# A change to a kernel

A Trainium2 kernel in raw Bass. Each change is traced through the code before it is run; then its result is given, and at the end why.

## The inputs

From the reference program:

~~~python
D_MODEL = 1024
BATCH = 1
SEQ = 256
DEPTH = 2
N_MIXERS = 2
N_A = (DEPTH + 1) // 2
N_B = DEPTH // 2
D_FF = 2816
LRU_WIDTH = D_MODEL
LRU_HEADS = 16
LRU_HEAD_DIM = LRU_WIDTH // LRU_HEADS
LRU_C = 8.0
CONV_WIDTH = 4
SG_WIDTH = D_MODEL
SG_HEADS = 8
SG_HEAD_DIM = SG_WIDTH // SG_HEADS
CHUNK = 128
NORM_EPS = 1e-6
N_META = 16
ATT_HEAD_DIM = 64
ATT_HEADS = D_MODEL // ATT_HEAD_DIM
ATT_KV_HEADS = ATT_HEADS // 8
ATT_WIDTH = ATT_HEADS * ATT_HEAD_DIM
ATT_KV_WIDTH = ATT_KV_HEADS * ATT_HEAD_DIM
WINDOW = 128
ATT_BLOCK = 128
ROT_DIM = ATT_HEAD_DIM // 4
ROPE_THETA = 500000.0
M_HEADS = 4
M_V_DIM = D_MODEL // M_HEADS
M_QK_DIM = M_V_DIM // 2
M_WIDTH = M_HEADS * M_V_DIM
M_QK_WIDTH = M_HEADS * M_QK_DIM
CHUNK_2 = 64
CONV_K = 4
MIX_WIDTH = ATT_WIDTH + M_WIDTH
SPLIT_SIZES = (ATT_WIDTH, ATT_KV_WIDTH, ATT_KV_WIDTH, ATT_WIDTH,
               M_QK_WIDTH, M_QK_WIDTH, M_WIDTH, M_HEADS, M_HEADS, M_WIDTH, M_WIDTH)
IN_WIDTH = sum(SPLIT_SIZES)
EPS = 1e-6
def setup_inputs(seed=0):
    out = dict(first_inputs(seed))
    for name, value in second_inputs(seed + 1).items():
        if name != "x":
            out[name + "_2"] = value
    return out
def setup_inputs(seed=0):
    import zlib
    import numpy as np
    out = dict(_drawn_inputs(seed))
    spreads = {}
    factors = {'rec_gate_a_b': 8.0,
     'rec_gate_x_b': 8.0,
     'sg_v_norm': 3.509,
     'norm_g_2': 8.0,
     'attn_q_norm_g_2': 8.0,
     'attn_k_norm_g_2': 8.0,
     'attn_sink_2': 8.0,
     'mlstm_conv_b_2': 46.096,
     'mlstm_b_i_2': 64.0,
     'mlstm_out_norm_g_2': 8.0}
    for name, (base, spread) in spreads.items():
        noise = np.random.default_rng([zlib.crc32(name.encode()), seed]).standard_normal(out[name].shape)
        drawn = base * np.exp(spread * noise) if base else spread * noise
        out[name] = __import__('jax').numpy.asarray(drawn.astype(out[name].dtype))
    for name, factor in factors.items():
        out[name] = (out[name] * factor).astype(out[name].dtype)
    return out
~~~

## The kernel

This version passes the check below. Parts that the changes do not touch are left out, as marked.

~~~python
import numpy as np
import concourse.bass as bass
from concourse import mybir
from contextlib import ExitStack
P = 128
D = 1024
NC8 = D // P
SEQ = 256
META = 16
L = META + SEQ
FF = 2816
NF = FF // P
DEPTH = 2
KU = 4
CU = 256
RING = 4
# ... lines 17 to 78 left out
    for _n, _k in _rows:
        PAR[_n] = (_t, _r, _k)
        _r += _k
def plan():
    units, pairs, phases = [], [], {}
    def phase(name, src, layer, rows, cols):
        ub, pb = len(units), len(pairs)
        for c0 in cols:
            ks = []
            k = 0
            while k < rows:
                n = min(KU, rows - k) if rows - k != 6 else 3
                ks.append((k, n))
                k += n
            pairs.append([(len(units) + j, k0, n) for j, (k0, n) in enumerate(ks)])
            units.extend((src, layer, k0, n, c0) for k0, n in ks)
        phases[name] = (ub, pb, len(cols))
    wide = range(0, D, CU)
    for l in range(DEPTH):
        for f in (1, 2):
            gate_up = [c + s * FF for c in range(0, FF, CU) for s in (0, 1)]
            phase(f"in{l}{f}", f"ffn{f}_w_in", l, NC8, gate_up)
            phase(f"out{l}{f}", f"ffn{f}_w_out", l, NF, wide)
            if f == 1:
                m = ("rec", "sg")[l]
                phase(m + "_b", m + "_w_in", 0, NC8, [D + c for c in wide])
                phase(m + "_a", m + "_w_in", 0, NC8, wide)
                phase(m + "_out", m + "_w_out", 0, NC8, wide)
    for l in range(DEPTH):
        for n, c in (("kv", [C_KV]), ("mif", [C_MIF]), ("aq", [C_AQ + c for c in wide]),
                     ("mqk", [C_MQK + c for c in wide]), ("mv", [C_MV + c for c in wide]),
                     ("mo", [C_MO + c for c in wide]), ("ag", [C_AG + c for c in wide]),
                     ("mg", [C_MG + c for c in wide])):
            phase(f"{n}{l}", "w_in_2", l, NC8, c)
        phase(f"proj{l}", "w_out_2", l, 2 * NC8, wide)
    return units, pairs, phases
UNITS, PAIRS, PHASES = plan()
STREAM = ("kv", "mif", "aq", "mqk", "mv", "mo", "ag", "mg")
STREAM_UNITS = sum(2 * PHASES[n + "0"][2] for n in STREAM)
ITEMS = [(g, hd) for g in range(2) for hd in [None, *range(8 * g, 8 * g + 8)]]
VISITS = {u: [] for u in range(STREAM_UNITS)}
for _c in range(9):
    VISITS[5 if _c == 0 else 7 + 2 * ((_c - 1) // 2)].append(("turn", _c))
VISITS[14].append(("rs", 0))
VISITS[15].append(("rt", 0))
VISITS[16].append(("rt", 1))
VISITS[17].append(("kx", 0))
for _c in range(6):
    VISITS[14 + 2 * (_c // 2)].append(("silu", _c))
DOUBLE = (22, 26, 30, 32)
for _v, _u in enumerate(sorted([*range(18, 35), *DOUBLE])):
    VISITS[_u].append(("att", _v))
assert _v == len(ITEMS) + 2
VISITS[24].append(("silu", 6))
VISITS[25].append(("silu", 7))
for _c in range(8):
    VISITS[23 + _c].append(("mvt", _c))
for _h in range(M_H):
    for _s, _at in enumerate((34, 36, 37, 39)):
# ... lines 138 to 143 stand in the diff
                attn_q_norm_g_2, attn_k_norm_g_2, attn_sink_2, mlstm_conv_w_2, mlstm_conv_b_2, mlstm_b_i_2,
                mlstm_b_f_2, mlstm_out_norm_g_2, w_out_2, out):
    fp32, fp32r = mybir.dt.float32, mybir.dt.float32r
    ALU, ACT = mybir.AluOpType, mybir.ActivationFunctionType
    MUL, ADD, SUB, MAX, MIN = ALU.mult, ALU.add, ALU.subtract, ALU.max, ALU.min
    dram = dict(ffn1_w_in=ffn1_w_in, ffn1_w_out=ffn1_w_out, ffn2_w_in=ffn2_w_in, ffn2_w_out=ffn2_w_out,
                rec_w_in=rec_w_in, rec_w_out=rec_w_out, sg_w_in=sg_w_in, sg_w_out=sg_w_out, w_in_2=w_in_2,
                w_out_2=w_out_2)
    NU = len(UNITS)
    with ExitStack() as ctx:
        def sb(name, shape, dt=fp32):
            return ctx.enter_context(nc.sbuf_tensor(name, shape, dt))
        def sem(name):
            return ctx.enter_context(nc.semaphore(name))
        ctx.enter_context(nc.allow_non_contiguous_dma(reason="gate columns and biases of a few elements"))
        raw = sb("raw", [P, RING, KU, CU])
        w_hi = sb("w_hi", [P, RING, KU, CU], fp32r)
        w_lo = sb("w_lo", [P, RING, KU, CU], fp32r)
        h = sb("h", [P, NC8, L])
        x_hi = sb("x_hi", [P, NC8 * L], fp32r)
        x_lo = sb("x_lo", [P, NC8 * L], fp32r)
        y_hi = sb("y_hi", [P, NF * SEQ], fp32r)
        y_lo = sb("y_lo", [P, NF * SEQ], fp32r)
        con = sb("con", [P, CONST_ALL])
        ones = sb("ones", [P, P])
        par_rows = sb("par_rows", [P, 2, P])
        par = sb("par", [P, 2, P])
        rstd = sb("rstd", [P, L])
        rms = sb("rms", [P, L])
        sumsq = sb("sumsq", [P, L])
        sq = sb("sq", [P, L])
        epsc = sb("epsc", [P, 1])
        root_of_eps = sb("root_of_eps", [P, 1])
        work = sb("work", [P, WORK_SLOTS * L])
        pre = sb("pre", [P, 2, L + 3])
        bank = [ctx.enter_context(nc.psum_tensor(f"bank{i}", [P, 512], fp32)) for i in range(8)]
        def cst(name, rows=P):
            return con[0:rows, CONST_AT[name]:CONST_AT[name] + CONST_W[name]]
        ident, tri = cst("ident"), cst("tri")
        def pcol(name, k, rows=P):
            t, r, _ = PAR[name]
            return par[0:rows, t, r + k:r + k + 1]
        at = [0]
        def region(slots, width=L):
            o = at[0]
            at[0] += slots * width
            assert at[0] <= WORK_SLOTS * L, at[0]
            return work[:, o:o + slots * width].rearrange("p (c n) -> p c n", n=width)
        ffn_t, ffn_s, ffn_r, ffn_h = (region(2, SEQ) for _ in range(4))
        mixer_at = at[0]
        rec_t, rec_s = (work[:, o * SEQ:(o + 4) * SEQ].rearrange("p (c n) -> p c n", n=SEQ) for o in (0, 4))
        rec_y, rec_x, rec_a, rec_g = (region(NC8, SEQ) for _ in range(4))
        rec_p = region(NC8, SEQ + 3)
        blocks_a, blocks_x = region(NC8, P), region(NC8, P)
        decay = region(12, NC8)
        ws_raw, ws_t, bs_all = region(NC8, P), region(NC8, P), region(NC8, P)
        at[0] = mixer_at
        sg_u, sg_v, sg_s = (region(NC8, SEQ) for _ in range(3))
        v_tok = region(2, D)
        sg_r = region(8, 2)
        at[0] = 0
        q = region(NC8)
        qk_at = at[0]
        qk = region(NC8)
        k_att, k_swap, v_att = region(1)[:, 0], region(1)[:, 0], region(1)[:, 0]
        mv = region(NC8)
        mvt = region(3, D)
        prob = region(2, AW)
        score = region(2, MW)
        norm_at = at[0]
        norms = region(4, NT * NR)
        pt = region(2, AW)
        own_at = at[0]
        va_z = region(3, VZ)
        q_tail = region(2, P)
        cos_g = region(2)
        rot_g = region(2, P)
        qsq = score[:, :, 0:L]
        qc, qs = pt[:, :, 0:L], prob[:, :, 0:L]
        r_t = region(1)[:, 0]
        att_s = region(12, 4)
        g_row = region(6)
        g_tok = region(3, 8)
        den_s = region(8, 4)
        s_b = work[:, own_at:own_at + L]
        diag = work[:, own_at + L:own_at + L + 3 * P].rearrange("p (c n) -> p c n", n=P)
        k_up = cos_g
        m_arg, m_pt = score[:, 0, :], score[:, 1, :]
        pt_at = norm_at - MW
        def wide_qk(c, a):
            return work[:, qk_at + c * L + a:qk_at + c * L + a + FULL]
        def wide_pt(at_):
            return work[:, pt_at + at_:pt_at + at_ + FULL]
        n_sq = pt[:, :, 0:L]
        gate_x, gate_t = prob[:, :, 0:L], region(2)
        exp_b, m_b = gate_t[:, 0, :], gate_t[:, 1, :]
        g_x2 = cos_g
        sinks = sb("sinks", [P, DEPTH * ATT_H])
        sink_tail = sb("sink_tail", [P, 2 * DEPTH])
        neg_sinks = sb("neg_sinks", [P, DEPTH * ATT_H])
        neg_tail = sb("neg_tail", [P, 2 * DEPTH])
        gbias = sb("gbias", [4, 2 * DEPTH])
        xrow = work[:, 0:3 * D].rearrange("p (t n) -> p t n", n=D)
        orow = work[:, 0:2 * D].rearrange("p (t n) -> p t n", n=D)
# ... lines 248 to 253 stand in the diff
        act_hi = sem("act_hi")
        act_ready = sem("act_ready")
        act_new = sem("act_new")
        silu_done, gate_scaled = sem("silu_done"), sem("gate_scaled")
        meta_loaded, meta_t, meta_read, padded = (sem(n) for n in ("meta_loaded", "meta_t", "meta_read", "padded"))
        par_loaded, con_loaded, x_loaded, blk_loaded, sg_loaded, first_par = (
            sem(n) for n in ("par_loaded", "con_loaded", "x_loaded", "blk_loaded", "sg_loaded", "first_par"))
        ones_set, zero_set, cleared = sem("ones_set"), sem("zero_set"), sem("cleared")
        par_t, par_ready, xt_done, xt_read = sem("par_t"), sem("par_ready"), sem("xt_done"), sem("xt_read")
        sq_done, last_sq, sum_done, rms_done = sem("sq_done"), sem("last_sq"), sem("sum_done"), sem("rms_done")
        pool_ch, dch, ach = sem("pool_ch"), sem("dch"), sem("ach")
        final_new, fin_sq, fin_sum = sem("final_new"), sem("fin_sq"), sem("fin_sum")
        decay_e, decay_v = sem("decay_e"), sem("decay_v")
        conv_new, gates_mm, gates_sig, gated_in, ax_new, a2_new, mult2, mult_new = (
            sem(n) for n in ("conv_new", "gates_mm", "gates_sig", "gated_in", "ax_new", "a2_new", "mult2", "mult_new"))
        rec_gelu, rec_bx, scanned = sem("rec_gelu"), sem("rec_bx"), sem("scanned")
        sg_gelu, sg_sqs, sg_sum, sg_rms = sem("sg_gelu"), sem("sg_sqs"), sem("sg_sum"), sem("sg_rms")
        ws_tr, ws_read, vt_tr, vt_read, sg_mm, sg_read = (
            sem(n) for n in ("ws_tr", "ws_read", "vt_tr", "vt_read", "sg_mm", "sg_read"))
        cos_ready, qsq_new, qc_new, turn_mm, q_ready = (
            sem(n) for n in ("cos_ready", "qsq_new", "qc_new", "turn_mm", "q_ready"))
        rs_new, rt_mm, rt_read, k_ready, tail_new = (
            sem(n) for n in ("rs_new", "rt_mm", "rt_read", "k_ready", "tail_new"))
        kx_mm, kx_read, k_swapped = sem("kx_mm"), sem("kx_read"), sem("k_swapped")
        s_mm, s_max, s_exp, s_rec, s_prob0, s_prob = (
            sem(n) for n in ("s_mm", "s_max", "s_exp", "s_rec", "s_prob0", "s_prob"))
        s_tr, s_pt, s_pv, s_out = sem("s_tr"), sem("s_pt"), sem("s_pv"), sem("s_out")
        g_nx, g_e, g_cm, g_exp = sem("g_nx"), sem("g_e"), sem("g_cm"), sem("g_exp")
        tap0, conv2_new, qk_tanh, qk_new, mt_tr, mt_read = (
            sem(n) for n in ("tap0", "conv2_new", "qk_tanh", "qk_new", "mt_tr", "mt_read"))
        m_bc, m_qk, m_arg_new, m_exp_new, m_pt_new = (
            sem(n) for n in ("m_bc", "m_qk", "m_arg_new", "m_exp_new", "m_pt_new"))
        m_num, m_sq, m_den, m_ms, ms_read = sem("m_num"), sem("m_sq"), sem("m_den"), sem("m_ms"), sem("ms_read")
        m_diag, m_bb, m_sb, m_hm = sem("m_diag"), sem("m_bb"), sem("m_sb"), sem("m_hm")
        gate_act, ot_tr, stored = sem("gate_act"), sem("ot_tr"), sem("stored")
        ot_read = [sem(f"ot_read{g}") for g in range(4)]
        block = ctx.enter_context(nc.Block())
        def xview(t, k, n):
            return t[:, k * n:(k + 1) * n]
        SPLITS = {}
        cnt = 0
        for name, k in [("x_in01", 8), ("y_out01", NF), ("x_rec_b", 8), ("y_rec_out", 8), ("x_in02", 8), ("y_out02", NF),
                        ("x_in11", 8), ("y_out11", NF), ("x_sg_b", 8), ("y_sg_out", 8), ("x_in12", 8), ("y_out12", NF),
                        ("x_kv0", 8), ("y_proj0", 16), ("x_kv1", 8), ("y_proj1", 16)]:
            SPLITS[name] = cnt
            cnt += k
        def units_of(pair):
            return PAIRS[pair]
        SG_LOADS = 16 * (3 + 16 * DEPTH + 3)
        @block.sync
        def _(sp):
            sp.dma_start(con[:, 0:P], consts[:, 0:P]).then_inc(con_loaded, 16)
            t, r, k = PAR["ffn1_norm"]
            sp.dma_start(par_rows[r:r + k, t, :], ffn1_norm.rearrange("l (c p) -> (l c) p", p=P)).then_inc(first_par, 16)
            sp.dma_start(xrow[0:META, 2, :], meta_2).then_inc(meta_loaded, 16)
            for t in range(2):
                sp.dma_start(xrow[:, t, :], x[0, t * P:(t + 1) * P, :]).then_inc(x_loaded, 16)
            rows = dict(ffn1_norm=ffn1_norm, ffn2_norm=ffn2_norm, mix_norm=mix_norm,
# ... lines 312 to 328 left out
            def load(U, src, wait):
                n = UNITS[U][3]
                if wait is not None:
                    sp.wait_ge(lo_made, wait)
                sp.dma_start(raw[:, U % RING, 0:n, :], src).then_inc(w_loaded[U % RING], 16)
# ... lines 334 to 348 left out
            def straight(name, first=0):
                ub, pb, npairs = PHASES[name]
                for pr in range(pb + first, pb + npairs):
                    for U, _, n in PAIRS[pr]:
                        src, l, k0, n, c0 = UNITS[U]
# ... lines 354 to 357 left out
                        if name.startswith("mif"):
                            sp.wait_ge(lo_made, U - RING + 1)
                            for g in range(2):
                                sp.dma_start(raw[:, U % RING, 0:n, 32 * g:32 * g + 4],
                                             a[k0 * P:(k0 + n) * P, c0 + 4 * g:c0 + 4 * g + 4].rearrange(
                                                 "(k p) n -> p k n", p=P)).then_inc(w_loaded[U % RING], 16)
                            continue
                        load(U, a[k0 * P:(k0 + n) * P, c0:c0 + CU].rearrange("(k p) n -> p k n", p=P),
                             U - RING + 1 if U >= RING else None)
            def gate_up(name):
                ub, pb, _ = PHASES[name]
                src, l, _, _, _ = UNITS[ub]
                cols = dram[src][l].rearrange("(s k p) (f j n) -> s f j p k n", k=KU, p=P, f=2, n=CU)
                first = 1 if ub == 0 else 0
                def turn(i):
                    for j in range(4):
                        U = ub + j
                        wait = U - RING + 1 + 4 * i
                        load(U, cols[j % 2, j // 2, i], None if isinstance(i, int) and wait <= 0 else wait)
# ... lines 377 to 388 left out
            for n in ("rec_b", "rec_a", "rec_out"):
# ... lines 390 to 407 left out
        MIF_UNITS = {U for l in range(DEPTH) for U, _, _ in PAIRS[PHASES[f"mif{l}"][1]]}
        LANDED = {}
        _c = [0] * RING
        for U in range(NU):
            _c[U % RING] += 32 if U in MIF_UNITS else 16
            LANDED[U] = _c[U % RING]
        LOOPED = {name: PHASES[name] for name in ("in01", "in02", "in11", "in12")}
        @block.tensor
        def _(pe):
            mm = nc.tensor.matmul
            def unit(U, k0, n, pair, npair_off, xs, N, first, last, ready, off, tiles=2, wide_x=False,
                     mid=None):
                hi, lo = xs
                pe.wait_ge(lo_made, U + 1 + off)
                s = U % RING
                for m in range(tiles):
                    T = 2 * pair + m
                    acc = bank[T % 4][:, 0:N]
                    if first and not (isinstance(off, int) and T - 3 + off // 2 <= 0):
                        pe.wait_ge(tile_read, T - 3 + tile_off(off))
                    for j in range(n):
# ... lines 429 to 431 left out
                        wh, wl = (t[:, s, j, m * P:(m + 1) * P] for t in (w_hi, w_lo))
# ... lines 433 to 444 left out
            def tile_off(off):
                return off // 2 if isinstance(off, int) else off_half[0]
# ... lines 447 to 459 left out
            def in_phase(name, n, ready):
                ub, pb, _ = PHASES[name]
# ... lines 462 to 472 left out
            def out_phase(name, ready, N=SEQ, after=None):
                ub, pb, npairs = PHASES[name]
# ... lines 475 to 512 left out
            pb = PHASES["rec_b"][1]
            for p in range(8):
                def after(j, r0=2 * p):
# ... lines 516 to 520 left out
                    if r0 + j in GATES_AT:
                        gate_products(GATES_AT.index(r0 + j))
# ... lines 523 to 528 left out
            ub, pb, _ = PHASES["sg_b"]
# ... lines 530 to 537 left out
            ub, pb, _ = PHASES["sg_a"]
# ... lines 539 to 582 left out
            for l in range(DEPTH):
# ... lines 584 to 680 left out
                def mvt_chunk(c):
                    n = NC8 * l + c
                    pe.wait_ge(tile_read, 2 * PHASES[f"mv{l}"][1] + c + 1)
# ... lines 684 to 759 left out
                for ph in STREAM:
                    pb = PHASES[f"{ph}{l}"][1]
                    narrow = l == DEPTH - 1 and ph in ("aq", "mo", "ag", "mg")
                    for p in range(PHASES[f"{ph}{l}"][2]):
                        pair(pb + p, xs, SEQ if narrow else L, ready=SPLITS[f"x_kv{l}"] if ph == "kv" else None,
                             after=visits, tiles=1 if ph == "mif" else 2, wide_x=narrow, mid=mid)
                pb = PHASES[f"proj{l}"][1]
# ... lines 767 to 776 left out
        def _(act):
            activation = nc.scalar.activation
            chain = [0]
            def split_w(U, off=0):
                if U >= NU:
                    return
                n, s = UNITS[U][3], U % RING
                act.wait_ge(w_loaded[s], LANDED[U] + (off * 4 if not isinstance(off, int) else 4 * off))
                if not (isinstance(off, int) and U - RING + 1 + off <= 0):
                    act.wait_ge(unit_done, U - RING + 1 + off)
                nc.scalar.copy(w_hi[:, s, 0:n, :], raw[:, s, 0:n, :]).then_inc(hi_made, 1)
# ... lines 788 to 793 left out
            def ahead(pr):
                for U, _, _ in units_of(pr):
                    split_w(U + LEAD)
# ... lines 797 to 804 left out
            def gate_turn(pb, ub, i, first=None):
                o4, o = 4 * i, (4 * i if not isinstance(i, int) else 4 * i)
                for U in (ub, ub + 1):
                    split_w(U + LEAD, o)
# ... lines 809 to 813 left out
                for U in (ub + 2, ub + 3):
                    split_w(U + LEAD, o)
                for m in range(2):
                    act.wait_ge(tile_read, 2 * pb + 2 + m + 1 + o4)
                    if isinstance(i, int):
# ... lines 819 to 823 left out
            def in_phase(name, n):
                ub, pb, _ = PHASES[name]
# ... lines 826 to 828 left out
            def out_phase(name, g, N=SEQ, T0=META, before=None, sq=True):
                ub, pb, npairs = PHASES[name]
                for p in range(npairs):
                    for U, _, _ in units_of(pb + p):
                        split_w(U + LEAD)
# ... lines 834 to 844 left out
            for c in range(NC8):
                act.wait_ge(xt_read, c + 1)
                split_x(x_hi, c, SEQ, h[:, c, META:L], pcol("ffn1_norm", c))
                if c == 2:
                    split_w(0)
            split_w(1)
            last_square(h[:, NC8 - 1, META:L], META)
            split_w(2)
            in_phase("in01", 0)
            act.wait_ge(decay_v, 1)
            activation(decay[:, 1, :], decay[:, 0, :], ACT.Exp).then_inc(decay_e, 1)
            out_phase("out01", lambda c: pcol("mix_norm", c))
            pb = PHASES["rec_b"][1]
# ... lines 858 to 863 left out
            def decays(cs):
# ... lines 865 to 868 left out
                for c in cs:
                    activation(rec_t[:, c % 4, :], rec_a[:, c, :], ACT.Tanh, scale=decay[:, 3, c:c + 1]).then_inc(ach, 1)
                chain[0] += len(cs)
                act.wait_ge(ach, chain[0])
                for c in cs:
                    activation(rec_a[:, c, :], rec_a[:, c, :], ACT.Exp, scale=decay[:, 2, c:c + 1]).then_inc(ax_new, 1)
# ... lines 875 to 887 left out
            for p in range(8):
                for U, _, _ in units_of(pb + p):
                    if r == 13:
                        gelu(0, 4)
                    split_w(U + LEAD)
# ... lines 893 to 915 left out
            _, pb, _ = PHASES["sg_b"]
# ... lines 917 to 924 left out
            _, pb, _ = PHASES["sg_a"]
# ... lines 926 to 949 left out
            for l in range(DEPTH):
                I0 = len(ITEMS) * l
                T0 = META if l == DEPTH - 1 else 0
                def turn(c):
                    n = 9 * l + c
                    src = k_att if c == 0 else q[:, c - 1, :]
                    act.wait_ge(tile_read, 2 * PHASES[f"kv{l}"][1] + 1 if c == 0 else 2 * PHASES[f"aq{l}"][1] + c)
# ... lines 957 to 1051 left out
                for ph in STREAM:
                    pb = PHASES[f"{ph}{l}"][1]
                    for p in range(PHASES[f"{ph}{l}"][2]):
                        for j, (U, _, _) in enumerate(units_of(pb + p)):
                            split_w(U + LEAD)
# ... lines 1057 to 1080 left out
                                if ph == "mo":
                                    for m in range(2):
                                        act.wait_ge(tile_read, T + m + 1)
                                        activation(mv[:, 2 * p + m, T0:L], mv[:, 2 * p + m, T0:L], ACT.Tanh,
                                                   scale=0.5).then_inc(gate_act, 1)
                                if ph in ("ag", "mg"):
                                    for m in range(2):
                                        act.wait_ge(tile_read, T + m + 1)
                                        activation(gate_t[:, m, T0:L], gate_x[:, m, T0:L], ACT.Tanh,
                                                   scale=0.5).then_inc(gate_act, 1)
                                    later = (ph, p)
                            for kind, n in [s for s in steps if s[0] != "turn"] + \
                                    [s for s in VISITS[min(u + 1, STREAM_UNITS - 1)] if s[0] == "turn"]:
                                do[kind](n)
                            u += 1
                out_phase(f"proj{l}", (lambda c: pcol("norm_g_2", NC8 + c)) if l == 0 else None, N=L, T0=0,
                          before=lambda: gate_chunks(*later), sq=l == 0)
            for g in range(2):
                act.wait_ge(ot_tr, g + 1)
                nc.scalar.copy(orow[:, g, 0:4 * P], bank[4 + g][:, :]).then_inc(ot_read[g], 1)
        @block.gpsimd
        def _(pool):
            nc.gpsimd.memset(ones[:, :], 1.0)
            nc.gpsimd.memset(epsc[:, :], EPS).then_inc(ones_set, 1)
            TT = nc.gpsimd.tensor_tensor
            chain = [0]
            def link(i_):
                chain[0] += 1
                i_.then_inc(pool_ch, 1)
                pool.wait_ge(pool_ch, chain[0])
            def squares(src, wait, T0, done, chunks=NC8 - 1):
                for c in range(chunks):
                    wait(c)
                    if c == 0:
                        link(TT(sumsq[:, T0:L], src(c), src(c), MUL))
                    else:
                        link(TT(sq[:, T0:L], src(c), src(c), MUL))
                        i_ = TT(sumsq[:, T0:L], sumsq[:, T0:L], sq[:, T0:L], ADD)
                        if c < chunks - 1:
                            link(i_)
                        else:
                            i_.then_inc(done, 1)
            def h_squares(n, name, T0):
                pb = PHASES[name][1]
                if n:
                    pool.wait_ge(sum_done, n + (n == 7))
                squares(lambda c: h[:, c, T0:L], lambda c: pool.wait_ge(tile_read, 2 * pb + c + 1), T0, sq_done)
            def gate_scale(f):
                def turn(i):
                    for m in range(2):
                        pool.wait_ge(silu_done, 22 * f + m + 1 + 2 * i)
                        TT(ffn_r[:, m, :], ffn_s[:, m, :], rstd[:, META:L], MUL).then_inc(gate_scaled, 1)
                with pool.Fori(0, FF // CU) as i:
                    turn(i)
            squares(lambda c: h[:, c, META:L], lambda c: pool.wait_ge(xt_read, c + 1), META, sq_done)
            nc.gpsimd.memset(blocks_a[:, :, :], 0.0)
            nc.gpsimd.memset(blocks_x[:, :, :], 0.0)
            nc.gpsimd.memset(pre[:, :, 0:3], 0.0)
# ... lines 1139 to 1144 stand in the diff
                    TT(rec_x[:, c, :], rec_x[:, c, :], rec_g[:, c, :], MUL).then_inc(gated_in, 1)
                if b:
                    pool.wait_ge(mult2, 4)
# ... lines 1148 to 1153 stand in the diff
            gate_scale(2)
            h_squares(4, "out11", META)
            pool.wait_ge(sum_done, 5)
            squares(lambda c: sg_v[:, c, :], lambda c: pool.wait_ge(sg_gelu, c + 1), META, sg_sqs, NC8)
            pool.wait_ge(sg_sum, 1)
            h_squares(5, "sg_out", META)
            pool.wait_ge(tile_read, 2 * PHASES["in12"][1])
            nc.gpsimd.memset(norms[:, :, :], 1.0)
            nc.gpsimd.memset(den_s[:, :, :], 1.0)
            nc.gpsimd.memset(g_tok[:, :, :], 0.0)
            nc.gpsimd.memset(att_s[:, :, :], 0.0)
            nc.gpsimd.memset(q_tail[:, :, :], 0.0)
            nc.gpsimd.memset(k_swap, 0.0)
            nc.gpsimd.memset(r_t, 0.0)
            nc.gpsimd.memset(g_row[:, 4, :], 0.0)
            nc.gpsimd.memset(pt[:, :, :], 0.0)
            nc.gpsimd.memset(m_pt[:, MOFF[2]:MW], 0.0)
            nc.gpsimd.memset(mvt[:, 2, :], 0.0).then_inc(padded, 1)
            pool.wait_ge(sg_loaded, SG_LOADS)
            nc.gpsimd.tensor_scalar(neg_sinks[:, :], sinks[:, :], -1.0, None, MUL)
            nc.gpsimd.tensor_scalar(neg_tail[:, :], sink_tail[:, :], -1.0, None, MUL).then_inc(cleared, 1)
            gate_scale(3)
            h_squares(6, "out12", META)
            pool.wait_ge(fin_sq, 2)
            pool.wait_ge(sum_done, 7)
            link(TT(sumsq[:, 0:L], mv[:, 0, :], mv[:, 1, :], ADD))
            for c in range(2, NC8):
                pool.wait_ge(fin_sq, c + 1)
                i_ = TT(sumsq[:, 0:L], sumsq[:, 0:L], mv[:, c, :], ADD)
                if c < NC8 - 1:
                    link(i_)
            i_.then_inc(fin_sum, 1)
            for l in range(DEPTH):
                I0 = len(ITEMS) * l
                def att(v):
                    if 1 <= v <= len(ITEMS):
                        g, hd = ITEMS[v - 1]
                        n = I0 + v - 1
                        i = (v - 1) % 2
                        pr, rec = prob[:, i, :], att_s[:, 8 + i, :]
                        TS = nc.gpsimd.tensor_scalar
                        pool.wait_ge(s_rec, n + 1)
                        if hd is None:
                            TS(pr[:, P:L], pr[:, P:L], rec[:, 0:1], None, MUL).then_inc(s_prob, 1)
                        else:
                            TS(pr[:, P:AW], pr[:, P:AW], rec[:, 1:2], None, MUL).then_inc(s_prob, 1)
                def turn(c):
                    n = 9 * l + c
                    src = k_att if c == 0 else q[:, c - 1, :]
                    pool.wait_ge(tile_read, 2 * PHASES[f"kv{l}"][1] + 1 if c == 0 else 2 * PHASES[f"aq{l}"][1] + c)
                    if c == 0:
                        pool.wait_ge(cos_ready, l + 1)
                        if l:
                            pool.wait_ge(m_hm, M_H * l)
                    if n >= 2:
                        pool.wait_ge(q_ready, n - 1)
                    TT(qs[:, n % 2, :], src, cst("sin"), MUL)
                    TT(qc[:, n % 2, :], src, cos_g[:, 0 if c else 1, :], MUL).then_inc(qc_new, 1)
                    if c == NC8:
                        nc.gpsimd.memset(va_z[:, :, :], 0.0)
                        pool.wait_ge(qc_new, n + 1)
                        nc.gpsimd.memset(k_up[:, :, :], 0.0).then_inc(padded, 1)
                def silu(c):
                    pool.wait_ge(qk_tanh, NC8 * l + c + 1)
                    link(TT(gate_t[:, c % 2, :], gate_t[:, c % 2, :], qk[:, c, :], MUL))
                    TT(qk[:, c, :], qk[:, c, :], gate_t[:, c % 2, :], ADD).then_inc(qk_new, 1)
                for u in range(STREAM_UNITS):
                    for kind, n in VISITS[u]:
                        if kind in ("att", "turn", "silu"):
                            dict(att=att, turn=turn, silu=silu)[kind](n)
                if l == 0:
                    h_squares(7, "proj0", 0)
        @block.vector
        def _(dve):
            V = nc.vector
            TT, TS, STT = V.tensor_tensor, V.tensor_scalar, V.scalar_tensor_tensor
            chain = [0]
            def link(i_):
                chain[0] += 1
                i_.then_inc(dch, 1)
                dve.wait_ge(dch, chain[0])
# ... lines 1235 to 1240 stand in the diff
            def ahead(pr):
                for U, _, _ in units_of(pr):
                    split_w(U + LEAD)
            def split_x(dst_lo, dst_hi, k, N, src, count, scale=None):
                dve.wait_ge(act_hi, count + 1)
                hi = xview(dst_hi, k, N).bitcast(fp32)
                if scale is None:
                    i_ = TT(xview(dst_lo, k, N), src, hi, SUB)
                else:
                    i_ = STT(out=xview(dst_lo, k, N), in0=src, scalar=scale, in1=hi, op0=MUL, op1=SUB)
                i_.then_inc(act_ready, 1)
            def inverse(n, T0):
                dve.wait_ge(rms_done, n + 1)
                link(V.reciprocal(rstd[:, T0:L], rms[:, T0:L]))
            def wait_tile(pr, m, off=0):
                if m == 0 and len(units_of(pr)) and pr not in ONE_TILE:
                    dve.wait_ge(first_done, FIRSTS[pr] + 1 + (off // 2 if isinstance(off, int) else 2 * off_i[0]))
                else:
                    dve.wait_ge(unit_done, units_of(pr)[-1][0] + 1 + off)
            off_i = [0]
            ONE_TILE = {PHASES[f"mif{l}"][1] for l in range(DEPTH)}
            FIRSTS = {}
            k_ = 0
            for pr_ in range(len(PAIRS)):
                FIRSTS[pr_] = k_
                k_ += pr_ not in ONE_TILE
            def tile(pr, m, N):
                return bank[(2 * pr + m) % 4][:, 0:N]
            def scaled(pr, m, dst, N, T0, off=0):
                wait_tile(pr, m, off)
                TT(dst, tile(pr, m, N), rstd[:, T0:L], MUL).then_inc(tile_read, 1)
            def gate_turn(pb, ub, i, f, count, first=None):
                o = 4 * i
                off_i[0] = i
                for U in (ub, ub + 1):
                    split_w(U + LEAD, o)
                if first is not None:
                    inverse(first, META)
                for m in range(2):
                    scaled(pb, m, ffn_t[:, m, :], SEQ, META, o)
                for U in (ub + 2, ub + 3):
                    split_w(U + LEAD, o)
                for m in range(2):
                    wait_tile(pb + 1, m, o)
                    dve.wait_ge(gate_scaled, 22 * f + m + 1 + 2 * i)
                    TT(ffn_h[:, m, :], tile(pb + 1, m, SEQ), ffn_r[:, m, :], MUL).then_inc(tile_read, 1)
                for m in range(2):
                    dve.wait_ge(act_hi, count + m + 1 + 2 * i)
                    if isinstance(i, int):
                        lo, hi = (xview(t, 2 * i + m, SEQ) for t in (y_lo, y_hi))
                    else:
                        lo, hi = (t[:, bass.ds(i * (2 * SEQ) + m * SEQ, SEQ)] for t in (y_lo, y_hi))
                    TT(lo, ffn_h[:, m, :], hi.bitcast(fp32), SUB).then_inc(act_ready, 1)
            def in_phase(name, f, n, count):
                ub, pb, _ = PHASES[name]
                gate_turn(pb, ub, 0, f, count, first=n)
                if name == "in01":
                    parameters()
                with dve.Fori(1, FF // CU) as i:
                    gate_turn(pb, ub, i, f, count)
            def out_phase(name, g, count, half=0.5, N=SEQ, T0=META, before=None):
                ub, pb, npairs = PHASES[name]
                for p in range(npairs):
                    for U, _, _ in units_of(pb + p):
                        split_w(U + LEAD)
# ... lines 1306 to 1316 left out
            V.tensor_copy(par[:, 0, 0:16], bank[0][:, 0:16]).then_inc(par_ready, 1)
            dve.wait_ge(par_ready, 1)
            dve.wait_ge(meta_t, 1)
            V.tensor_copy(h[:, :, 0:META], bank[1][:, 0:NC8 * META].rearrange("p (c n) -> p c n", n=META)).then_inc(meta_read, 1)
            for c in range(NC8 + 1):
                if c < NC8:
                    dve.wait_ge(xt_done, c + 1)
                    V.tensor_copy(h[:, c, META:L], bank[4 + c % 4][:, 0:SEQ]).then_inc(xt_read, 1)
# ... lines 1325 to 1327 left out
                if c == 3:
                    split_w(0)
            split_w(1)
            split_w(2)
            def parameters():
                rows1 = sum(k for (t, _, k) in PAR.values() if t == 1)
                dve.wait_ge(par_t, 2)
                V.tensor_copy(par[:, 0, 16:P], bank[5][:, 16:P])
                V.tensor_copy(par[:, 1, 0:rows1], bank[5][:, P:P + rows1]).then_inc(par_ready, 1)
# ... lines 1337 to 1339 left out
            def log1p(dst, e, t0, t1, t2, part=None):
                if part in (None, 0):
                    link(TS(t0, e, 2.0, None, ADD))
                    link(V.reciprocal(t1, t0))
                    link(TT(t0, e, t1, MUL))
                    link(TT(t1, t0, t0, MUL))
# ... lines 1346 to 1352 left out
            link(STT(out=decay[:, 0, :], in0=lam, scalar=-1.0, in1=lam, op0=MUL, op1=MIN))
            V.tensor_copy(decay[:, 11, :], decay[:, 0, :]).then_inc(decay_v, 1)
            dve.wait_ge(decay_e, 1)
            log1p(decay[:, 4, :], decay[:, 1, :], decay[:, 5, :], decay[:, 6, :], decay[:, 7, :])
            link(TS(decay[:, 8, :], lam, -1.0, 0.0, MUL, MAX))
            link(TT(decay[:, 9, :], decay[:, 8, :], decay[:, 4, :], ADD))
            TS(decay[:, 2, :], decay[:, 9, :], -8.0, None, MUL)
            TS(decay[:, 3, :], decay[:, 9, :], 8.0, None, MUL).then_inc(decay_v, 1)
            out_phase("out01", lambda c: pcol("mix_norm", c), SPLITS["x_rec_b"])
            pb = PHASES["rec_b"][1]
# ... lines 1363 to 1380 left out
            def scans(cs):
                for c in cs:
                    dve.wait_ge(mult_new, c // 4 + 1)
                    dve.wait_ge(gated_in, c + 1)
                    TT(rec_x[:, c, :], rec_x[:, c, :], rec_p[:, c, 0:SEQ], MUL).then_inc(rec_bx, 1)
                for c in cs:
                    dve.wait_ge(rec_bx, c + 1)
                    V.tensor_tensor_scan(rec_g[:, c, :], rec_a[:, c, :], rec_x[:, c, :], 0.0, MUL, ADD).then_inc(scanned, 1)
            def outputs(cs):
                for c in cs:
                    dve.wait_ge(scanned, c + 1)
                    dve.wait_ge(rec_gelu, c + 1)
                    TT(rec_y[:, c, :], rec_y[:, c, :], rec_g[:, c, :], MUL).then_inc(act_new, 1)
# ... lines 1394 to 1397 left out
            for p in range(8):
                for j, (U, _, _) in enumerate(units_of(pb + p)):
# ... lines 1400 to 1407 left out
                    split_w(U + LEAD)
# ... lines 1409 to 1433 left out
            _, pb, _ = PHASES["sg_b"]
            for p in range(4):
# ... lines 1436 to 1440 left out
                if p == 1:
                    dve.wait_ge(ws_tr, 1)
                    for c in range(NC8):
                        i_ = TT(ws_t[:, c, :], bank[5 + c // 4][:, (c % 4) * P:(c % 4 + 1) * P], tri, MUL)
                        if c % 4 == 3:
                            i_.then_inc(ws_read, 1)
            _, pb, _ = PHASES["sg_a"]
# ... lines 1448 to 1451 left out
            link(V.reciprocal(sg_r[:, 1, :], sg_r[:, 0, :]))
# ... lines 1453 to 1465 left out
            def outputs2(cs):
                for c in cs:
                    dve.wait_ge(sg_gelu, NC8 + c + 1)
                    TT(sg_s[:, c, :], sg_s[:, c, :], sg_u[:, c, :], MUL).then_inc(act_new, 1)
# ... lines 1470 to 1492 left out
            def rsqrt(y, x, t):
# ... lines 1494 to 1496 left out
                for _ in range(3):
                    link(TT(t, y, y, MUL))
                    link(STT(out=t, in0=t, scalar=-0.5, in1=x, op0=MUL, op1=MUL))
                    link(STT(out=y, in0=t, scalar=1.5, in1=y, op0=ADD, op1=MUL))
            for l in range(DEPTH):
# ... lines 1502 to 1513 left out
                def gates_in(pr):
# ... lines 1515 to 1518 left out
                    TT(g_row[0:4, 3, :], b0[0:4, 0:L], rstd[0:4, :], MUL)
                    link(TT(g_row[0:4, 0, :], b0[32:36, 0:L], rstd[32:36, :], MUL))
                    TS(g_row[0:4, 3, :], g_row[0:4, 3, :], gbias[:, l:l + 1], None, ADD)
                    link(TS(g_row[0:4, 0, :], g_row[0:4, 0, :], gbias[:, DEPTH + l:DEPTH + l + 1], None, ADD))
                    V.tensor_copy(g_row[0:1, 4, 0:1], g_row[0:1, 0, 0:1]).then_inc(tile_read, 2)
                    STT(out=g_row[0:4, 1, :], in0=g_row[0:4, 0, :], scalar=-1.0, in1=g_row[0:4, 0, :], op0=MUL,
                        op1=MIN).then_inc(g_nx, 1)
                def forget_rows(part):
# ... lines 1527 to 1531 left out
                    link(STT(out=g_row[0:4, 1, :], in0=g_row[0:4, 0, :], scalar=0.0, in1=g_row[0:4, 5, :], op0=MIN, op1=SUB))
                    link(V.memset(g_row[0:4, 0, :], 1.0))
                    link(V.tensor_tensor_scan(g_row[0:4, 2, :], g_row[0:4, 0, :], g_row[0:4, 1, :], 0.0, MUL, ADD))
                    link(TT(g_row[0:4, 3, :], g_row[0:4, 3, :], g_row[0:4, 2, :], SUB))
                    link(V.tensor_tensor_scan(g_row[0:4, 4, :], g_row[0:4, 3, :], g_row[0:4, 3, :], 0.0, MAX, MAX))
                    link(TT(g_row[0:4, 5, :], g_row[0:4, 2, :], g_row[0:4, 4, :], ADD))
# ... lines 1538 to 1545 left out
                def turn(c):
# ... lines 1547 to 1549 left out
                    TT(dst, bank[5 + n % 2][:, 0:L], qc[:, n % 2, :], ADD).then_inc(q_ready, 1)
                def rt():
                    dve.wait_ge(rt_mm, 2 * l + 2)
                    TT(k_att, k_att, bank[6][:, 0:L], MUL).then_inc(k_ready, 1)
                    for g in range(2):
                        for e in range(2):
                            i_ = TT(q_tail[g * DH:(g + 1) * DH, g, e * DH:(e + 1) * DH].rearrange("p (c t) -> p c t", t=TAIL),
# ... lines 1557 to 1560 left out
                def kx():
                    dve.wait_ge(kx_mm, l + 1)
                    dve.wait_ge(padded, l + 2)
                    V.tensor_copy(k_up[0:DH, 0, :], k_att[0:DH, :])
                    for t, (a, b) in enumerate(LT):
                        i_ = V.tensor_copy(va_z[0:b - a, t, DH:VZ].rearrange("p (g n) -> p g n", n=P)[:, :, 0:DH],
                                           bank[5][0:b - a, t * P:(t + 1) * P].rearrange("p (g n) -> p g n", n=DH))
                    link(i_)
                    V.memset(k_att[0:DH, :], 0.0)
                    V.tensor_copy(g_tok[:, 0:2, :], bank[5][:, 3 * P:3 * P + 16].rearrange("p (t n) -> p t n", n=8))
                    V.tensor_copy(g_tok[0:TAIL, 2, :], bank[5][0:TAIL, 3 * P + 16:3 * P + 24]).then_inc(kx_read, 1)
                def att(v):
                    if v < len(ITEMS):
# ... lines 1574 to 1580 left out
                        if hd is None:
                            link(V.tensor_tensor_reduce(s[:, 0:L], bank[4][:, 0:L], cst("tmask"), 1.0, NEG, ADD, MAX, mx[:, 0:1]))
                            TS(nm[:, 0:1], mx[:, 0:1], -1.0, neg_tail[:, 2 * l + g:2 * l + g + 1], MUL, MIN).then_inc(s_max, 1)
                        else:
                            am = cst("amask")
                            V.tensor_tensor_reduce(s[:, 0:P], bank[4][:, 0:P], am[:, 0:P], 1.0, NEG, ADD, MAX, mx[:, 0:1])
                            link(V.tensor_tensor_reduce(s[:, P:AW], bank[4][:, P:AW], am[:, P:AW], 1.0, NEG, ADD, MAX,
# ... lines 1588 to 1593 left out
                    if v >= 3:
                        g, hd = ITEMS[v - 3]
                        n = I0 + v - 3
                        if hd is None:
                            dve.wait_ge(s_pv, n + 1)
                            V.tensor_copy(q[:, 4 * g:4 * g + 4, 2 * P:L],
                                          bank[7][:, 0:DH].rearrange("p (c t) -> p c t", t=TAIL)).then_inc(s_out, 1)
                        elif hd % 2:
                            dve.wait_ge(s_pv, n + 1)
                            V.tensor_copy(q[:, hd // 2, 0:2 * P], bank[7][:, 0:2 * P]).then_inc(s_out, 1)
                def att_later(v):
                    if v < len(ITEMS):
                        i = v % 2
                        dve.wait_ge(s_exp, I0 + v + 1)
                        link(TT(att_s[:, 10 + i, 0:2], att_s[:, 3 * i + 2, 0:2], att_s[:, 6 + i, 0:2], ADD))
                        V.reciprocal(att_s[:, 8 + i, 0:2], att_s[:, 10 + i, 0:2]).then_inc(s_rec, 1)
# ... lines 1610 to 1624 left out
                def ml(hd, stage):
                    n = M_H * l + hd
                    if stage == 0:
# ... lines 1628 to 1630 left out
                        for t, (a, b) in enumerate(LT):
                            i_ = TT(m_arg[0:b - a, MOFF[t]:MOFF[t] + b - a], bank[4][0:b - a, a:b],
                                    con[0:b - a, CONST_AT["mmask"]:CONST_AT["mmask"] + b - a], ADD)
                        i_.then_inc(m_arg_new, 1)
                def ml_later(hd, stage):
# ... lines 1636 to 1647 left out
                    if stage == 1:
# ... lines 1649 to 1652 left out
                        for r, c in small:
                            i_ = TT(den_s[r, 0, c], bank[4][r, 400 + c.start:400 + c.stop], den_s[r, 0, c], MAX)
                        i_.then_inc(m_den, 1)
                        dve.wait_ge(m_den, n + 1)
                        link(TT(den_s[:, 0, 0:3], den_s[:, 0, 0:3], g_tok[:, :, 4 + hd], MAX))
# ... lines 1658 to 1687 left out
                def gated(ph, p):
# ... lines 1689 to 1694 left out
                    for m in range(2):
# ... lines 1696 to 1701 left out
                        else:
                            if m == 0:
                                dve.wait_ge(m_hm, M_H * l + p + 1)
                            i_ = TT(mv[:, c, T0:L], mv[:, c, T0:L], gate_x[:, m, T0:L], MUL)
                        i_.then_inc(act_new, 1)
                def gated_lo(ph, p):
                    for m in range(2):
# ... lines 1709 to 1713 left out
                        TT(y_lo[:, cols], src[:, c, T0:L], y_hi[:, cols].bitcast(fp32), SUB).then_inc(act_ready, 1)
# ... lines 1715 to 1745 left out
                def attention_unit(U, ph, p, j, pr, steps):
# ... lines 1747 to 1749 left out
                    for kind, n in steps:
                        do[kind](n)
                        if not split:
                            split_w(U + LEAD)
# ... lines 1754 to 1761 left out
                for ph in STREAM:
                    pb = PHASES[f"{ph}{l}"][1]
                    for p in range(PHASES[f"{ph}{l}"][2]):
                        pr = pb + p
                        for j, (U, _, _) in enumerate(units_of(pr)):
# ... lines 1767 to 1781 left out
                            split_w(U + LEAD)
# ... lines 1783 to 1806 left out
            for g in (2, 3):
                c0, n, _ = OUT_GROUPS[g]
                dve.wait_ge(ot_tr, g + 1)
                V.tensor_copy(orow[:, :, c0 * P:(c0 + n) * P],
# ... lines 1811 to 1832 left out
~~~

## The check

Each version is built for the chip and then run in the instruction-level simulator with its race detector on. The run must end, and the outputs must be finite and agree with the reference within bounds. A version can fail by a data race, a semaphore race, a deadlock, NaN or inf, wrong values, a read of memory that it has not written, or a refusal by the build. The simulator fills memory that was never written with NaN and refuses most reads of bytes that still belong to an earlier tile.

## Change 1, to the kernel above

~~~diff
--- before.py
+++ after.py
@@ -138,6 +138,7 @@
         VISITS[4 * _h + _at].append(("ml", (_h, _s)))
 OUT_GROUPS = [(0, 4, [0]), (0, 4, [1]), (4, 2, [0, 1]), (6, 2, [0, 1])]
 GATES_AT = (3, 5, 7, 8)
+POOL_LO = [PAIRS[PHASES["rec_b"][1]][0][0] + r for r in (10, 14, 16, 18)]
 def build_stack(nc: bass.Bass, consts, x, ffn1_norm, ffn1_w_in, ffn1_w_out, mix_norm, ffn2_norm, ffn2_w_in, ffn2_w_out,
                 rec_w_in, rec_conv_w, rec_conv_b, rec_gate_a_w, rec_gate_a_b, rec_gate_x_w, rec_gate_x_b, rec_lambda,
                 rec_w_out, sg_w_in, sg_v_norm, sg_w_s, sg_b_s, sg_w_out, final_norm, meta_2, norm_g_2, w_in_2,
@@ -248,6 +249,7 @@
         w_loaded = [sem(f"w_loaded{i}") for i in range(RING)]
         hi_made = sem("hi_made")
         lo_made = sem("lo_made")
+        pool_lo = sem("pool_lo")
         unit_done = sem("unit_done")
         first_done = sem("first_done")
         tile_read = sem("tile_read")
@@ -1139,6 +1141,10 @@
             nc.gpsimd.memset(rec_p[:, :, 0:3], 0.0).then_inc(zero_set, 1)
             gate_scale(0)
             h_squares(1, "out01", META)
+            def split_w(U):
+                n, s = UNITS[U][3], U % RING
+                pool.wait_ge(hi_made, U + 1)
+                TT(w_lo[:, s, 0:n, :], raw[:, s, 0:n, :], w_hi[:, s, 0:n, :].bitcast(fp32), SUB).then_inc(pool_lo, 1)
             for b in (0, 4):
                 for c in range(b, b + 4):
                     pool.wait_ge(gates_sig, 2 * c + 2)
@@ -1148,6 +1154,8 @@
                 for c in range(b, b + 4):
                     pool.wait_ge(ax_new, c + 1)
                     TT(rec_s[:, c % 4, :], rec_a[:, c, :], rec_a[:, c, :], MUL).then_inc(a2_new, 1)
+                for U in POOL_LO[1:] if b else POOL_LO[:1]:
+                    split_w(U)
             h_squares(2, "rec_out", META)
             gate_scale(1)
             h_squares(3, "out02", META)
@@ -1235,6 +1243,11 @@
             def split_w(U, off=0):
                 if U >= NU:
                     return
+                if isinstance(off, int) and U + off in POOL_LO:
+                    return
+                if isinstance(off, int) and U + off - 1 in POOL_LO:
+                    dve.wait_ge(pool_lo, POOL_LO.index(U + off - 1) + 1)
+                    dve.sem_inc(lo_made, 1)
                 n, s = UNITS[U][3], U % RING
                 dve.wait_ge(hi_made, U + 1 + off)
                 TT(w_lo[:, s, 0:n, :], raw[:, s, 0:n, :], w_hi[:, s, 0:n, :].bitcast(fp32), SUB).then_inc(lo_made, 1)
~~~

### Trace

1. The hunks in order.
 - Hunk 1: new list `POOL_LO`, unit numbers relative to the first `rec_b` unit.
 - Hunk 2: new semaphore `pool_lo`.
 - Hunk 3: a GpSimd `split_w(U)`. It waits on `hi_made`, reads `raw` and `w_hi`, writes `w_lo`, increments `pool_lo`.
 - Hunk 4: GpSimd calls it after each half of the `for b in (0, 4)` loop, one unit in the first half and three in the second.
 - Hunk 5: the Vector `split_w` returns for those units. At the following unit it waits on `pool_lo` and issues `dve.sem_inc(lo_made, 1)`.

2. Hunk 1 numbers. `in01` has 11*2 = 22 pairs; 8 rows split as 4+4, so 44 units (0..43). `out01` has 22 rows split 4,4,4,4,3,3, so 4*6 = 24 units (44..67). Hence `rec_b` is 68..75, `rec_a` 76..83, `rec_out` 84..91. `POOL_LO` = 78, 82, 84, 86. Ring slots (mod 4) are 2, 2, 0, 2. No two entries are adjacent, so U-1 in `POOL_LO` never coincides with U in `POOL_LO`, and the early return cannot swallow an owed increment.

3. Does every skipped unit get its increment? The Vector loop `for p in range(8): ... split_w(U + LEAD)` visits units 68..83. The preamble splits 0, 1 and 2, which points to `LEAD` = 3, though its definition is left out. Then 79, 83 and 85 are split at visits 76, 80 and 82; 86 is skipped at visit 83, and 87 is split at the first visit of `rec_out`, U = 84. `in02` starts at 92, beyond the list. In the `Fori` bodies `off` is no int, so both new tests fail there; the static turn of `in01` has U at most 6. All four increments are issued, once each, and the total of `lo_made` is unchanged.

4. Do the values still mean what consumers take them to mean? After unit 77 `lo_made` is 78. The `sem_inc` after `pool_lo` >= 1 makes 79, and unit 79 makes 80. PE waits `lo_made` >= U+1 = 79 for unit 78, which follows the GpSimd write through `pool_lo`. The load of unit 82 into the same raw slot waits for 82-4+1 = 79, again after GpSimd has read `raw`. The indices 1..4 of `pool_lo` match the issue order 78, 82, 84, 86.

5. Is the `w_lo` slot free when GpSimd writes it? The only wait is `pool.wait_ge(hi_made, U + 1)`. For U = 78 that is 79, incremented by ACT's copy after `act.wait_ge(unit_done, U - RING + 1 + off)` = 75, so unit 74, the previous user of slot 2, is finished on PE. For 82, 84 and 86 the waits are unit_done 79, 81, 83, covering units 78, 80, 82. ACT has also waited for `w_loaded`, so `raw` is complete. This write has the same protection as the Vector one.

6. Legality on GpSimd. All three operands are SBUF, each [128, n, 256] with n = 4 for 8-row and 8-row projections, as a plain `tensor_tensor` subtract. No PSUM is touched, and the output tile `w_lo` is the same fp32r tile with the same fp32 bitcast of `w_hi`. Apart from the splits themselves, of which 82, 84 and 86 follow one another in slots 2, 0 and 2, GpSimd's neighbours touch `rec_s`, `rec_x` and square buffers, not the ring, so no cross-core dependency between consecutive GpSimd instructions arises.

7. Can the first GpSimd split block in a cycle? Vector waits for `pool_lo` 1 at visit 76, relative 8. GpSimd gets there after `gates_sig` 8 and `ax_new` 4. `GATES_AT` = (3,5,7,8) has four entries for eight chunks; two chunks per entry puts chunks 0..3 at relative units 3 and 5, before PE needs 78. PE may still run units 76 and 77, since `lo_made` 78 comes from earlier Vector work. Beyond its load (`w_loaded`), ACT's split of 79 needs only `unit_done` 76. ACT's `decays` uses GpSimd-independent inputs in the printed lines. No printed edge makes `ax_new` 4 need unit 78.

8. The second half. Vector waits for `pool_lo` 2 at visit 80, relative 12. GpSimd needs `gates_sig` 16, `mult2` 4 and `ax_new` 8 first. The last gate products are at relative unit 8, before the block. PE can run through unit 81 with `lo_made` 82; unit 80 opens a pair whose banks need the tiles of pair 76/77, read by Vector around visit 77. ACT can continue to visit 81, whose split of 84 needs unit 80 done. The printed `if r == 13: gelu(0, 4)` places ACT work at relative 13. `mult2` comes from a left-out line; if it were issued by Vector only after relative 12, the waits would form a cycle. The printed lines do not show that. The placements at 10 and 14 fall after the two halves' gate work.

9. Units 84 and 86 follow 82 in GpSimd's queue. Their `hi_made` 85 and 87 need ACT splits that wait for `unit_done` 81 and 83. Unit 82 can run once 82 is split and counted, so `unit_done` 83 follows. GpSimd's `h_squares(2, "rec_out", META)` stands after these and waits for later tiles, so it is not needed earlier.

10. Is `sem_inc` ordered with the Vector increments of the same semaphore? The Trainium skill's PSUM page states that a sequencer-only increment waits only for earlier instructions to be dispatched. If the subtract for unit 77 were still in flight, the bare increment could lift `lo_made` to 78 early, and PE or the load of unit 81 would be released too soon. `pool_lo` >= 1 follows `hi_made` 79, which rests on `unit_done` 75 and so does not itself cover unit 77.

11. What lies between? Unit 77 is split at visit 74 and the increment is issued at visit 76, two visits later; likewise 81 to 83, 83 to 85 and 85 to 87. The work between includes recurrence steps. In `scans`, `dve.wait_ge(rec_bx, c + 1)` awaits Vector's own later `TT`, and in `outputs`, `dve.wait_ge(scanned, c + 1)` does the same. The Trainium skill calls Vector a strict FIFO, so a wait satisfied by a later Vector instruction's completion implies the earlier subtract completed. The exact lines between visits 74 and 76 are left out (1400 to 1433), so this closes by probable placement only. It is the weakest point.

12. Weighing. Counting, slot reuse, legality and value arithmetic close on printed lines. Remaining risks are the bare `sem_inc` overtaking the preceding subtract and, less likely, a late `mult2`. The riskiest new access is GpSimd's write of `w_lo`; ACT's `unit_done` wait behind `hi_made` closes it. The forecast is a pass, with a semaphore race as the main alternative.

Verdict before the run: it passes the check (chance of passing: 60 in 100).

### Result

The version failed with a semaphore race.

~~~text
SemaphoreRace: DVE (I-13422) increments semaphore 105:lo_made from 82 to 83 and is not ordered after SP (I-241)'s wait for it >= 81, which can be met by DVE (I-13398) (incremented it to 81) and also by this update: on hardware the wait may pass after either.
~~~

## Trying a fix

Step 10 found it: the bare `dve.sem_inc(lo_made, 1)` for unit 82, I-13422 (82 to 83), is unordered after subtract I-13398 (to 81), which meets I-241's wait. The increment must follow `lo_made` = U + off - 1, here 82; a Vector wait there covers all four.

~~~diff
--- before.py
+++ after.py
@@ -1248,4 +1248,5 @@
                 if isinstance(off, int) and U + off - 1 in POOL_LO:
                     dve.wait_ge(pool_lo, POOL_LO.index(U + off - 1) + 1)
+                    dve.wait_ge(lo_made, U + off - 1)
                     dve.sem_inc(lo_made, 1)
                 n, s = UNITS[U][3], U % RING
~~~

At the split of unit 83 the new wait asks for 82, exactly the increments of units 0 to 81, all issued earlier. The bare increment then follows every increment that a consumer's wait for at most 82 counted. The same holds at 79, 85 and 87, with waits for 78, 84 and 86. The wait cannot block on later Vector work, and no count changes. What remains is a second ordering fault in the left-out recurrence lines or a block around units 84 and 86. Chance of passing: 86 in 100.

The patched version passed the check.

The pass confirms that a Vector wait on `lo_made` before the bare increment supplies the missing order, and that no count was wrong and no deadlock over `mult2` follows. The failing run shows the need at the split of unit 83; neither run shows whether the two later places, at the splits of 85 and 87, needed the wait. The patched version was not run on a chip. The patch cures the fault and keeps the four GpSimd subtracts. Vector's queue now waits there until its earlier subtracts have completed.

## Why change 1 failed

The deciding rule is in the Trainium skill's PSUM page: semaphore operations run on the sequencer, which waits only until earlier engine instructions are dispatched, not until they complete. Before the change every increment of `lo_made` rode on a Vector subtract in a strict FIFO, so the count rose in unit order. By the same page a chip could be harmed too (not run).

The trace in hindsight. Step 11 went wrong. Step 10 had found the mechanism, and step 11 closed it with "this closes by probable placement only", assuming a self-wait of Vector between each pair of visits. No printed line places one between unit 81's subtract and the increment at unit 83. The printed `split_w` has only the wait on `pool_lo` there, and step 10's test repeated for unit 82 gives `unit_done` 79, which covers neither unit 80 nor unit 81. FIFO order of engine instructions does not bind a sequencer increment.

Step 4 is incomplete for the same reason: "After unit 77 `lo_made` is 78" and "makes 79" take issue order for completion order. The two waits it checked, both for 79, do hold, because 79 needs every Vector subtract up to unit 77 as well as the increment. It left the waits for lower counts unchecked, and step 12's claim that "value arithmetic" closes on printed lines falls with it.

The unit numbers, slots and visit counts hold, given `LEAD` = 3. Step 8's fear about `mult2` was no fault: the patched version keeps those waits and passes.

To carry over. When a change replaces an increment carried by an engine instruction with a bare sequencer increment on the same counter, check that the bare increment is ordered after the earlier carriers have completed, or else after each consumer's wait that does not count it; FIFO order of the engine gives neither.
